# A change to a kernel

A Trainium2 kernel in Tile. Each change is traced through the code before it is run; then its result is given, and at the end why.

## The inputs

From the reference program:

~~~python
D_MODEL = 1024
BATCH = 1
SEQ = 1024
DEPTH = 1
GRID_W = 64
CTX_LEN = 256
MIX_WIDTH = D_MODEL
POOL_WIDTH = MIX_WIDTH // 2
N_POOL_GROUPS = 4
POOL_GROUP_DIM = POOL_WIDTH // N_POOL_GROUPS
POOL_WINDOWS = (2, 4, 8, 16)
ATTN_WIDTH = MIX_WIDTH - POOL_WIDTH
N_HEADS = 8
HEAD_DIM = ATTN_WIDTH // N_HEADS
NA_KH = 8
NA_KW = 16
NA_QB = 16
NA_KB = 32
NA_NCB = GRID_W // NA_QB
D_FF = 4 * D_MODEL
N_MOD = 6
EPS = 1e-6
kernel_name = 'hybrid_pool_natten_dit_block'
_drawn_inputs = setup_inputs
def setup_inputs(seed: int = 0) -> dict:
    key = jax.random.key(seed)
    ks = jax.random.split(key, 17)
    D = D_MODEL
    nrm = jax.random.normal
    return {
        'x': nrm(ks[0], (BATCH, SEQ, D), jnp.float32),
        'c': nrm(ks[1], (BATCH, D), jnp.float32),
        'ctx': nrm(ks[2], (BATCH, CTX_LEN, D), jnp.float32),
        'c_ctx': nrm(ks[3], (D,), jnp.float32),
        'w_mod': nrm(ks[4], (DEPTH, D, N_MOD * D), jnp.float32) * (0.5 * D ** -0.5),
        'b_mod': nrm(ks[5], (DEPTH, N_MOD * D), jnp.float32) * 0.02,
        'g_pre_mix': 1.0 + 0.1 * nrm(ks[6], (DEPTH, D), jnp.float32),
        'g_post_mix': 1.0 + 0.1 * nrm(ks[7], (DEPTH, D), jnp.float32),
        'g_pre_mlp': 1.0 + 0.1 * nrm(ks[8], (DEPTH, D), jnp.float32),
        'g_post_mlp': 1.0 + 0.1 * nrm(ks[9], (DEPTH, D), jnp.float32),
        'w_in': nrm(ks[10], (DEPTH, D, POOL_WIDTH + 3 * ATTN_WIDTH), jnp.float32) * D ** -0.5,
        'pool_w': nrm(ks[11], (DEPTH, N_POOL_GROUPS, POOL_GROUP_DIM, POOL_GROUP_DIM), jnp.float32) * POOL_GROUP_DIM ** -0.5,
        'pool_scale': 1.0 + 0.1 * nrm(ks[12], (DEPTH, POOL_WIDTH), jnp.float32),
        'rpb': 0.1 * nrm(ks[13], (DEPTH, N_HEADS, 2 * NA_KH - 1, 2 * NA_KW - 1), jnp.float32),
        'w_out': nrm(ks[14], (DEPTH, MIX_WIDTH, D), jnp.float32) * MIX_WIDTH ** -0.5,
        'w_mlp_in': nrm(ks[15], (DEPTH, D, D_FF), jnp.float32) * D ** -0.5,
        'w_mlp_out': nrm(ks[16], (DEPTH, D_FF, D), jnp.float32) * D_FF ** -0.5,
    }
def setup_inputs(seed=0):
    import zlib
    import numpy as np
    out = dict(_drawn_inputs(seed))
    spreads = {}
    factors = {'rpb': 8.0}
    for name, (base, spread) in spreads.items():
        noise = np.random.default_rng([zlib.crc32(name.encode()), seed]).standard_normal(out[name].shape)
        drawn = base * np.exp(spread * noise) if base else spread * noise
        out[name] = __import__('jax').numpy.asarray(drawn.astype(out[name].dtype))
    for name, factor in factors.items():
        out[name] = (out[name] * factor).astype(out[name].dtype)
    return out
~~~

## The kernel

This version passes the check below. Parts that the changes do not touch are left out, as marked.

~~~python
from contextlib import ExitStack, contextmanager
from itertools import chain, islice
import numpy as np
import concourse.bass as bass
import concourse.tile as tile
from concourse import mybir
from concourse.masks import make_identity
from concourse._compat import with_exitstack
F32 = mybir.dt.float32
F32R = mybir.dt.float32r
AF = mybir.ActivationFunctionType
ALU = mybir.AluOpType
PSUM = bass.MemoryType.PSUM
DRAM = bass.MemoryType.DRAM
P = 128
D = 1024
KT = D // P
SEQ = 1024
NT = SEQ // P
CTX = 256
GW = 64
NH = 8
HD = 64
# ... lines 24 to 28 left out
BIG = 3.0e38
QR, QC = 16, 8
NM = GW // QC
NLOC = 3 * P
NKEY = NLOC + CTX
# ... lines 34 to 65 left out
        of = w[:, :, :, :, q]
# ... lines 67 to 78 left out
def hybrid_block(ctx, tc, x, ctx_in, w_mod, mod_pages, w_u, b_mod, gp1, gp2, w_in, pool_w, rpb, w_out, w1, w2, vectors,
                 mask, edge, out):
    nc = tc.nc
    sub, mul, add = ALU.subtract, ALU.mult, ALU.add
    const = ctx.enter_context(tc.tile_pool(name="const", bufs=1))
    wraw = ctx.enter_context(tc.tile_pool(name="wraw", bufs=4))
    whl = ctx.enter_context(tc.tile_pool(name="whl", bufs=8))
# ... lines 86 to 90 left out
    def sm(name, n, bufs=1):
        return small.tile([P, n], F32, tag=name.split("_")[0], name=name, bufs=bufs)
# ... lines 93 to 108 left out
    tiles = lambda a: a.rearrange("(m p) d -> m p d", p=P)
# ... lines 110 to 117 left out
        nc.scalar.activation(junk, src, AF.Square, scale=D ** -0.5, accum_out=ms)
# ... lines 119 to 161 left out
    def add_to(to, more):
        nc.gpsimd.dma_start(to, more, accum_op=add)
# ... lines 164 to 171 left out
    def modulated(tmp, name, src, scale, shift, hi, lo, n, on_act=False, kept=None):
# ... lines 173 to 206 left out
    def mod_gate(name, acc, g, bank):
        nc.vector.tensor_tensor(acc[:, :256], mod_sums_of(name, acc, bank), g, mul)
# ... lines 209 to 217 left out
    ps_t = ctx.enter_context(tc.tile_pool(name="ps_t", bufs=2, space=PSUM))
    def lasting(name):
        return ps_t.tile([P, 512], F32, tag="T", name=name)
    sx = cst("sx", [P, KT])
    a2, s2 = cst("a2", [P, KT]), cst("s2", [P, KT])
    with tc.tile_pool(name="ps1", bufs=6, space=PSUM) as ps1, tc.tile_pool(name="tmp1", bufs=3) as tmp:
        def bank(name):
            if name[:2] == "pm" or name in ("pxt5", "pxb2", "pxb3", "pxb4", "pxb5", "pct2", "pct3"):
                return lasting(name)
            return ps1.tile([P, 512], F32, tag="mm", name=name)
# ... lines 228 to 281 left out
        def turned(to, n, k):
# ... lines 283 to 304 left out
        s1 = [cst(f"s1{v}", [P, KT]) for v in range(2)]
# ... lines 306 to 345 left out
        def latent_high(b, k, copy):
            h = hx[b][k] = page(f"hx{b}_{k}", F32R)
            src, scale, shift = xT[k][:, b * 512 : (b + 1) * 512], a1[0][:, k : k + 1], s1[0][:, k : k + 1]
# ... lines 349 to 359 left out
        def passes(b, js, k, n, of=None):
            if not pus[b]:
                pus[b] += [bank(f"pu{j}_{b}") for j in js]
            low, r = ((0, hx[b][k][:, :512]), (1, hx[b][k][:, :512]), (0, hx[b][k][:, 512:]))[n]
# ... lines 364 to 398 left out
        for _ in range(4):
# ... lines 400 to 518 left out
        pxb[1] = bank("pxb5")
# ... lines 520 to 569 left out
        def in_weights(name, raw, kk):
            return high_low(f"{name}{kk}", raw[kk], 1.0 if kk < 2 else -1.0)
        raw_k = [load(f"wk{kk}", pair(w_in, kk, 1024, 512)) for kk in range(KT // 2)]
# ... lines 573 to 577 left out
        def stored_sum(name, place, a, b):
            stored[name] = dram.tile([P, 4, 512], F32, tag=f"tok{name}", name=f"tok{name}")
            for i, (to, ai, bi) in enumerate(zip(quarter(place), quarter(a), quarter(b))):
                nc.vector.tensor_tensor(to, ai, bi, add)
                nc.sync.dma_start(stored[name][:, i], to)
# ... lines 583 to 592 left out
        def combined_more(n, block):
            for of in "KQ":
                add_to(combined[n, of], combined[block, of] if (block, of) in combined else weight_block(block, of))
# ... lines 596 to 601 left out
        for _ in stored_sum("S1", "A22", "A21", "A22"):
            pass
        for _ in stored_sum("S3", "A21", "A21", "A11"):
            pass
        combined_more("T1", "B11")
        sums = chain(stored_sum("S2", "A11", "A22", "A11"), stored_sum("S4", "A12", "A12", "A11"))
        for _ in islice(sums, 4):
            pass
        pus[1] += [bank(f"pu{j}_1") for j in (2, 3)]
        for k in range(2):
            some_sums(1, (2, 3), k)
        pct = [bank(f"pct{kk}") for kk in range(KT // 2)]
# ... lines 614 to 620 left out
        def context(k):
# ... lines 622 to 625 left out
            modulated(tmp, f"hc{k}", pct[k // 2][:, (k % 2) * 256 : (k % 2) * 256 + 256], a1[1][:, k : k + 1],
                      s1[1][:, k : k + 1], hi, lo, 256, on_act=True)
            hc.append((hi, lo, page_of[-1][:, o : o + 512]))
        page_of, raw_v = [], []
        for what, n in (("w", 0), ("c", 0), ("c", 1), ("s", 2), ("c", 2), ("c", 3), ("w", 1), ("c", 4), ("c", 5), ("w", 2),
# ... lines 631 to 636 left out
            else:
                for _ in islice(sums, n):
# ... lines 639 to 641 left out
        for _ in sums:
# ... lines 643 to 652 left out
        accs = {}
        kept_row = dram.tile([P, D], F32, tag="row", name="row")
        def mod_parts(name, c, n):
            accs[name] = mod_begin(name, c, page)
            yield
            for k in range(n):
                mod_add(accs[name], mod_part(name, c, k), sx, k)
                if name == "sh" and k == KT - 1:
                    nc.gpsimd.dma_start(kept_row, accs[name])
                yield
        def column_sums(name, acc, bank):
            nc.scalar.copy(acc[:, :256], mod_sums_of(name, acc, bank))
        def columns_of(name, to):
            nc.gpsimd.dma_start(to, gates[name].rearrange("o (k p) -> p (o k)", p=P))
        scale2 = cst("sc2", [P, KT])
        rest.append(mod_parts("sh", 3, KT))
        rest.append(mod_parts("sc", 4, KT // 2))
# ... lines 670 to 675 left out
        pwh, pwl = (tmp.tile([P, 512], F32R, tag=f"pw{n}", name=f"pw{n}", bufs=1) for n in "hl")
        dT = []
        def pooled(g, up):
            w = WINDOWS[g]
            lo, hi = w // 2, w - 1 - w // 2
            bufs = [page(f"sa{g}"), page(f"sb{g}")]
            cur, span, i = up, 1, 0
            while span < w:
                nxt = bufs[i % 2]
# ... lines 685 to 688 left out
            ed = tmp.tile([P, 16], F32, tag="ed", name=f"ed{g}", bufs=2)
# ... lines 690 to 697 left out
            dp = bufs[i % 2]
# ... lines 699 to 707 left out
        def difference(g):
            differences[g] = pooled(g, up[g]).rearrange("p (r m c) -> p m r c", r=QR, m=NM)
# ... lines 710 to 712 left out
        def context_keys(j, ks):
            if j not in pkc:
                pkc[j] = bank(f"pkc{j}")
            for k in ks:
                hi, lo = (wk(wgt, k, n, j * P, P) for n in range(2))
                products = [(pkc[j][:, :512], hi, hc[k][2]), (pkc[j][:, :CTX], lo, hc[k][0])]
                for n, (ps, w, h) in enumerate(products if k < KT - 1 else products[::-1]):
                    nc.tensor.matmul(ps, w, h, start=(k == 0 and n == 0), stop=(k == KT - 1 and n == 1))
        def context_kept(j):
            nc.scalar.copy(kc[:, j], pkc[j][:, :CTX])
# ... lines 723 to 731 left out
        for kk in range(KT // 2):
            wgt.append(in_weights("wv", raw_v, kk))
            if kk == 1:
# ... lines 735 to 739 left out
        mix = {n: [None] * 4 for n in ("A11", "A12", "A22", "S1", "S2", "S3", "S4")}
        def pool_out(g):
            y = pools[g] = page(f"y{g}")
            for b in range(2):
                ps = bank(f"py{g}_{b}")
# ... lines 745 to 747 left out
                nc.scalar.activation(y[:, b * 512 : (b + 1) * 512], ps, AF.Identity, scale=npcol[:, g : g + 1])
        def pool_mixed(g):
            mp = mix["A11"][g] = wraw.tile([P, 1024], F32R, tag="raw", name=f"mix0_{g}")
# ... lines 751 to 762 left out
        with tc.issue_after(last[ET.DVE]), tc.issue_after(last[ET.Activation]):
            for i in range(2):
                ps = bank(f"pvc{i}")
                token_group(ps, wgt, ctx_tok(i))
                nc.scalar.copy(vcp[:, i * 512 : (i + 1) * 512], ps)
# ... lines 768 to 774 left out
        rows_of = {n: [(hx[b][k][:, :512], hx[b][k][:, 512:]) for k in range(4 * kh, 4 * kh + 4)]
                   for n, b, kh in (("A11", 0, 0), ("A12", 0, 1), ("A22", 1, 1))}
        def token_raw(name):
            raw = [tmp.tile([P, 512], F32, tag="t", name=f"{name}r{i}", bufs=7) for i in range(4)]
# ... lines 779 to 794 left out
        def pair_split(i):
            n, of = pairs[i]
            scale = 1.0 if of == "K" else -HD ** -0.5
            weights[n, of] = high_low(f"w{of}{n}", raws.pop(i), scale if n == "B11" else -scale)
        rows = [("sc", 4, k) for k in range(4, KT)] + [("a", 2, k) for k in range(KT)]
        def row_load(i):
            raws[rows[i]] = mod_part(*rows[i])
        def row_sum(i):
            name, _, k = rows[i]
            if name not in accs:
                accs[name] = mod_begin(name, 2, page)
            mod_add(accs[name], raws.pop(rows[i]), sx, k)
        plan = ("ww", "wr", "wr", "wr", "r", "wr", "r", "wr", "r", "w", "", "wr", "", "wr", "r", "w", "r", "w", "", "w", "", "w")
        turns = {"w": iter([(pair_load, pair_split, i) for i in range(len(pairs))]),
                 "r": iter([(row_load, row_sum, i) for i in range(len(rows))])}
        ring = [next(turns[c]) for c in "".join(plan)]
        assert next(turns["r"], None) is None and next(turns["w"], None) is None
        loads, uses = iter(ring), iter(ring)
        def fetch(n=1):
            for get, _, i in islice(loads, n):
                get(i)
# ... lines 816 to 826 left out
        for n, m in enumerate((4, 5, 6, 7, 0, 1, 2, 3)):
            ps = bank(f"pv{m}")
            token_group(ps, wgt, lat_tok(m // 4, m % 4))
            nc.scalar.copy(vp[m // 2][:, (m % 2) * 512 : (m % 2) * 512 + 512], ps)
# ... lines 831 to 848 left out
            if n == 6:
# ... lines 850 to 852 left out
                sraw["S1"] = token_raw("S1")
        vb = [vp[m // 2][:, (m % 2) * 512 : (m % 2) * 512 + 512] for m in range(NM)]
        tabs, msk = [], []
        def mask_page():
            mskp = page("msk")[:, : 2 * NLOC]
            nc.sync.dma_start(mskp, mask)
            msk.append(mskp.rearrange("p (a i r c) -> p a i r c", a=2, i=3, r=QR))
        def tables(j):
            if j < 2:
                tabs.append([page(f"tab{j}{e}") for e in range(2)])
                for t in tabs[j]:
                    nc.gpsimd.memset(t[:, NLOC:NKEY], 0.0)
# ... lines 865 to 871 left out
            for e in range(2):
                uv = u[:, e, : QR * TC].rearrange("p (r c) -> p r c", c=TC)
                t = tabs[j % 2][e]
                for a, o in ((1, 0), (0, NKEY)):
# ... lines 876 to 882 left out
        def apart(src, hi, lo, pool):
# ... lines 884 to 886 left out
            (nc.scalar.copy if pool == "lo" else nc.gpsimd.tensor_copy)(hi, src)
# ... lines 888 to 890 left out
        def key_parts(j, b, spare=False, pool=False):
            if kparts[j] is None:
# ... lines 893 to 901 left out
        def result(of, j, b):
            if of == "K":
                if kT[j] is None:
                    kT[j] = page(f"kT{j}")
                return kT[j][:, b * 512 : (b + 1) * 512]
            if qT[j][b] is None:
# ... lines 908 to 911 left out
        operand = {"P1": ("A11", "B11"), "P2": ("A12", "B21"), "P6": ("S2", "T2"), "P5": ("S1", "T1"), "P3": ("S4", "B22"),
                   "P7": ("S3", "T3"), "P4": ("A22", "T4")}
        def kept_product(name, of, j, src):
# ... lines 915 to 917 left out
            if name == "P1":
                nc.scalar.copy(out(0, 1), src)
            elif name == "P2":
                nc.scalar.copy(out(0, 0), src)
# ... lines 922 to 927 left out
            elif name == "P7":
# ... lines 929 to 931 left out
        def half_product(name, of, j, banks):
            a, w = operand[name]
            seventh(banks[j], j, a, weights[w, of], name not in ("P2", "P3", "P4"))
        products = [(n, of) for n in ("P1", "P2", "P6", "P5", "P3") for of in "KQ"] + [("P7", "K"), ("P4", "K")]
        pool_order.__exit__(None, None, None)
        with in_order(ET.PE, ET.Pool, ET.Activation, ET.DVE, ET.SP) as pooling:
            banks = {of: [bank(f"p{of}{j}") for j in range(2)] for of in "KQ"}
            use(-1)
            for step, (n, of, j) in enumerate([(n, of, j) for n, of in products for j in range(2)]):
                half_product(n, of, j, banks[of])
                use(step)
                if step in (5, 9, 17):
                    name = {5: "S1", 9: "S4", 17: "S3"}[step]
                    parts = token_operand(name, sraw[name])
                if step in (5, 7, 9, 11, 17, 19):
                    next(parts)
                    next(parts)
                if step in (7, 11):
                    name = {7: "S4", 11: "S3"}[step]
                    sraw[name] = token_raw(name)
                if step == 14:
                    mask_page()
                if step == 20:
                    for _ in tables(0):
                        pass
                if step in (21, 22):
                    for g in range(2):
                        pool_mixed(2 * (step - 21) + g)
                kept_product(n, of, j, banks[of][j])
                if step == 10:
                    kcs += [page(f"kc{n}", F32R) for n in "hl"]
                    split(kcp, *kcs)
                if step == 22:
                    key_parts(0, 0, True)
    with (
        tc.tile_pool(name="ps_s", bufs=2, space=PSUM) as ps_s,
        tc.tile_pool(name="ps_o", bufs=1, space=PSUM) as ps_o,
        tc.tile_pool(name="att", bufs=1) as att,
# ... lines 970 to 976 stand in the diff
            j, m = units[i]
            inner = 0 < m < NM - 1
            n = NKEY if inner else 4 * P
            o = 1 if m == 0 else 0
            q = qparts[j, m // 4]
            ck = [a[:, j * CTX : (j + 1) * CTX] for a in kcs]
            cols = slice((m % 4) * P, (m % 4 + 1) * P)
            heads = [slice(e * HD, (e + 1) * HD) for e in range(2)]
            S = [ps_s.tile([P, 1024], F32, tag="S", name=f"S{j}_{m}_{e}") for e in range(2)]
            ts = slice((m - 1) * P, (m + 2) * P) if inner else slice((m + o - 1) * P, (m + o + 1) * P)
            local = [a[:, ts] for a in kparts[j]]
            parts = ((128, local), (512, ck)) if inner else ((0, ck), (256, local))
            for c0, k in parts:
                for n_q, n_k in ((0, 0), (0, 1), (1, 0)):
# ... lines 991 to 1015 stand in the diff
            sp = probs[i, e]
            nc.scalar.activation(sp, sp, AF.Exp, bias=least[i, e], scale=-1.0, accum_out=sums[i][:, e : e + 1])
        def share(i):
            ri = sm(f"ri_{i}", 2, 3)
            nc.vector.reciprocal(ri, sums[i])
            shares[i] = att.tile([P, P], F32, tag="ri", name=f"rb{i}", bufs=2)
# ... lines 1022 to 1030 stand in the diff
                for h, hs in enumerate(halves):
                    nc.tensor.transpose(to(h), src(hs), ident[hs, hs])
            both(lambda h: sides[h][:, :HD], lambda hs: shares[i][hs])
            for e in range(2 if inner else 0):
                both(lambda h: sides[h][:, (e + 1) * HD : (e + 2) * HD], lambda hs: probs[i, e][hs, 4 * P : 5 * P])
            for c in range(4):
                for e in range(2):
                    o = (4 * e + c) * HD
                    both(lambda h: t[h][:, o : o + HD], lambda hs: probs[i, e][hs, c * P : (c + 1) * P])
        def fifth_kept(i):
            n = (3 if 0 < units[i][1] < NM - 1 else 1) * HD
            fifths[i] = att.tile([P, 384], F32, tag="px", name=f"px{i}", bufs=4).rearrange("p (h t) -> p h t", h=2)
            for h in range(2):
                nc.scalar.copy(fifths[i][:, h, :n], sides[h][:, :n])
        def turn_kept(i, h, copy):
            if h == 0:
                turns[i] = page(f"pt{i}").rearrange("p (e i t) -> p e i t", e=2, i=4)
            copy(turns[i].rearrange("p e i t -> p (e i) t")[:, :, h * HD : (h + 1) * HD],
                 turned[i][h].rearrange("p (a t) -> p a t", a=8))
        def values(i):
            j, m = units[i]
            vc = [vcp[:, 0:512], vcp[:, 512:1024]]
            if 0 < m < NM - 1:
                vs = vb[m - 1 : m + 2] + vc
            else:
                o = 1 if m == 0 else 0
                vs = vc + vb[m + o - 1 : m + o + 1]
            cols = slice((i % 2) * P, (i % 2 + 1) * P)
            for c, v in enumerate(vs):
                for e in range(2):
                    f = (2 * j + e) * HD
                    nc.tensor.matmul(pa[e * HD : (e + 1) * HD, cols], v[:, f : f + HD],
                                     turns[i][:, e, c] if c < 4 else fifths[i][:, :, (e + 1) * HD : (e + 2) * HD],
                                     start=(c == 0), stop=(c == len(vs) - 1))
        def weighed(i):
            j, m = units[i]
            if m == 0:
                heads[j] = page(f"f{j}")
            to = heads[j].rearrange("p (m h t) -> p m h t", h=2, t=HD)[:, m, ::-1, ::-1]
            nc.vector.tensor_tensor(to, pa[:, (i % 2) * P : (i % 2 + 1) * P].rearrange("p (h t) -> p h t", h=2),
                                    fifths[i][:, :, :HD], mul)
# ... lines 1072 to 1078 stand in the diff
                apart(src, hi, lo, True)
                return
            nc.scalar.copy(hi, src)
            lows.append(lambda: nc.vector.tensor_tensor(lo, src, hi.bitcast(F32), sub))
        def low():
            while lows:
                lows.pop(0)()
        def mixed_split(j, pool=False):
            mp = mix["A12"][j] = page(f"mix0_{4 + j}", F32R)
            high(heads[j][:, :512], mp[:, :512], mp[:, 512:], pool)
        def weight_split(n, pool=False):
            kk, cs = kks[n // 2], slice(n % 2 * 512, n % 2 * 512 + 512)
            if n % 2 == 0:
                wo[kk] = [whl.tile([P, 1024], F32R, tag="hl", name=f"wo0_{kk}{x}") for x in "hl"]
            hi, lo = wo[kk]
            high(raw_o[0, kk][:, cs], hi[:, cs], lo[:, cs], pool)
        def weight_load(h, kk):
            raw_o[h, kk] = page(f"wor{h}_{kk}")
            nc.sync.dma_start(raw_o[h, kk].rearrange("p (a f) -> p a f", a=2), pair(w_out, kk, h * 512, 512))
        ssm = [sm(f"ssm{h}", NT) for h in range(2)]
        mp1 = {}
        def out_sums(ps, a, w, t, begin):
            for k in range(4):
                mp = mix[a][k]
                three(ps, mp[:, t * P : (t + 1) * P], mp[:, 512 + t * P : 512 + (t + 1) * P],
                      wk(w, k, 0, 0, 512), wk(w, k, 1, 0, 512), begin and k == 0, k == 3, more=not begin)
# ... lines 1105 to 1110 left out
        def out_operand(name, k, src):
            mp = mix[name][k] = page(f"{name}_{k}", F32R)
            split(src, mp[:, :512], mp[:, 512:])
        def halves_of(name):
            both = [page(f"{name}{i}") for i in range(2)]
            return [both[t // 2][:, (t % 2) * 512 : (t % 2) * 512 + 512] for t in range(4)]
        both = [page(f"ss{i}") for i in range(2)]
        sa2 = [both[k // 2][:, (k % 2) * 512 : (k % 2) * 512 + 512] for k in range(4)]
        s3, s1a = [p[:, :512] for p in pools], [p[:, 512:] for p in pools]
        def out_load(name, row, col, pool=None):
            raw = page(name) if pool is None else pool.tile([P, 1024], F32, tag="raw", name=name)
            nc.sync.dma_start(halved(raw), out_block(row, col))
            return raw
        halved = lambda t: t.rearrange("p (a f) -> p a f", a=2)
        out_block = lambda kk, col: pair(w_out, kk, col * 512, 512)
        first_pool = in_order(ET.Pool)
        first_pool.__enter__()
        last_queries = [bank(f"pqv{j}") for j in range(2)]
        with in_order(ET.PE, ET.Activation, ET.DVE, ET.SP) as projected:
            def last_query(n, j):
                half_product(n, "Q", j, last_queries)
                kept_product(n, "Q", j, last_queries[j])
            query_parts(0, 0, True)
            key_parts(0, 1)
            query_parts(1, 0, True, True)
            with tc.issue_after(pooling[ET.Pool]):
# ... lines 1137 to 1143 stand in the diff
            table = [None] + [tables(j) for j in (1, 2, 3)]
            built = lambda j: next(table[j])
            out_of = lambda n: mod_out(n, accs[n])
            jobs = {0: [(built, 1), (key_parts, 1, 0), (key_parts, 1, 1)], 1: [(built, 1)], 2: [(built, 1)], 3: [(built, 1)],
                    4: [(built, 1)], 5: [(out_of, "a")], 6: [(out_of, "sc")], 7: [(query_parts, 1, 1, True, True)],
                    8: [(mixed_split, 0, True)], 9: [(built, 2), (out_of, "sh")],
                    10: [(columns_of, "sc", scale2), (built, 2)], 12: [(columns_of, "sh", s2), (built, 2)],
                    13: [(built, 2), (built, 2)], 14: [(query_parts, 3, 0, False, True)],
                    16: [(mixed_split, 1, True)], 17: [(query_parts, 2, 1, True, True)],
                    18: [(built, 3), (key_parts, 3, 0, False, True)], 20: [(built, 3), (built, 3)],
# ... lines 1154 to 1236 stand in the diff
            t2 = [out_load(f"to2_{kk}w", kk, 1, wraw) for kk in (2, 3)]
            t4 = [out_load(f"to4_{kk}w", kk, 0, wraw) for kk in (2, 3)]
            for i in range(2):
                add_to(t2[i], t1[i])
            add_to(heads[3][:, :512], sa2[3])
            for i in range(2):
                add_to(halved(t3[i]), out_block(i, 1))
            for i in range(2):
                add_to(t4[i], t2[i])
            first_pool.__exit__(None, None, None)
            wt1 = [high_low(f"to1_{t}", t1[t]) for t in range(2)]
            junk = lambda t: att.tile([P, NKEY], F32, tag="sp", name=f"jo0_{t}", bufs=6)[:, :512]
            out_operand("S2", 0, sa2[0])
            out_kept(0, 0, x[0], junk(0))
            out_operand("S2", 1, sa2[1])
            out_operand("S1", 3, s1a[3])
            out_kept(0, 1, x[1], junk(1))
            out_operand("S2", 2, sa2[2])
            out_operand("S2", 3, sa2[3])
            for t in (2, 3):
                out_kept(0, t, x[t], junk(t))
    with tc.tile_pool(name="ps2", bufs=6, space=PSUM) as ps2:
      def bank(name):
          if (name[:3] in ("phv", "pyi") or name in ("poz_0", "poz_1") or name[:2] == "px" and name[-2:] in ("_3", "_7")
                  or name in ("pyy_3", "pyv_3", "pyz_3")):
              return lasting(name)
          return ps2.tile([P, 512], F32, tag="mm", name=name)
      with ExitStack() as tmp2:
        tmp = tmp2.enter_context(tc.tile_pool(name="tmp2", bufs=4))
        out_weights = lambda name, raw: [high_low(f"{name}_{i}", r) for i, r in enumerate(raw)]
        def out_junk(h, t):
            return tmp.tile([P, 512], F32, tag="t", name=f"jo{h}_{t}")
        def out_less(h, t, a, b):
            c = tmp.tile([P, 512], F32, tag="z", name=f"co{h}_{t}", bufs=7)
# ... lines 1271 to 1279 left out
        def out_bank_sums(name, a, w):
            ps = [bank(f"{name}_{t}") for t in range(4)]
            for t in range(4):
                out_sums(ps[t], a, w, t, True)
# ... lines 1284 to 1297 left out
        def row_squared(t):
            root[t] = sm(f"sx_{t}", 1, 4)
# ... lines 1300 to 1306 left out
        s5, u2 = halves_of("so5_"), s1
        with tc.issue_after(projected[ET.DVE]), tc.issue_after(projected[ET.Activation]), in_order(ET.Activation, ET.DVE) as added:
            z = out_bank_sums("poz", "S1", wt1)
            wt2 = out_weights("to2", t2)
            y = out_bank_sums("poy", "S2", wt2)
            for k in range(4):
                out_operand("S4", k, heads[k][:, :512])
                if k == 1:
                    nc.scalar.copy(s5[0], z[0])
            for k in range(4):
                out_operand("S3", k, s3[k])
                if k < 3:
                    nc.scalar.copy(s5[k + 1], z[k + 1])
            wb22 = out_weights("bo22", b22)
            for t in range(4):
                out_operand("A22", t, heads[t][:, 512:])
                nc.vector.tensor_tensor(u2[t], y[t], u2[t], add)
                nc.vector.tensor_tensor(s5[t], u2[t], s5[t], sub)
            wt3 = out_weights("to3", t3)
            for t in range(4):
                row_load(t)
                out_sums(z[t], "S4", wb22, t, False)
# ... lines 1329 to 1357 left out
        less_a2, less_s2 = sm("na2", 8), sm("ns2", 8)
# ... lines 1359 to 1364 left out
        def transposed(kp):
            pts = []
            for o in range(2):
                k = 2 * kp + o
                pt = bank(f"px0_{k}")
# ... lines 1370 to 1373 left out
        def normal_pair(kp, pts):
            f = page(f"nf0_{kp}")
            a, d = a2, s2
            for o, pt in enumerate(pts):
                k = 2 * kp + o
                nc.scalar.activation(f[:, o * 512 : (o + 1) * 512], pt, AF.Identity, bias=d[:, k : k + 1],
                                     scale=a[:, k : k + 1])
            return f
        def side_pair(b, kp):
            pts = [bank(f"px{b}_{2 * kp + h}") for h in range(2)]
            for o in range(2):
                ks = slice((2 * kp + o) * P, (2 * kp + o + 1) * P)
                for i in range(4):
                    at = (4 * o + i) * HD
                    for h in range(2):
                        hs = slice(h * HD, (h + 1) * HD)
                        nc.tensor.transpose(pts[h][:, at : at + HD], mp1[4 * b + i][hs, ks], ident[hs, hs])
            return pts
        def normal_sides(b, kp, pts, on_dve):
# ... lines 1393 to 1395 left out
            for h in range(2):
                for o in range(2):
                    k = 2 * kp + o
                    to, pt = by_side[:, o, h], pts[h][:, o * 256 : (o + 1) * 256].rearrange("p (i t) -> p i t", i=4)
                    if h == on_dve:
                        nc.vector.tensor_scalar(to, pt, a[:, k : k + 1], d[:, k : k + 1], mul, add)
                    else:
                        nc.scalar.activation(to, pt, AF.Identity, bias=d[:, k : k + 1], scale=a[:, k : k + 1])
# ... lines 1404 to 1417 left out
        def last_product():
            for t in range(2):
                out_sums(v[t], "A22", wt4, t, False)
# ... lines 1421 to 1426 left out
            out_sums(v[2], "A22", wt4, 2, False)
# ... lines 1428 to 1432 left out
            out_sums(v[3], "A22", wt4, 3, False)
# ... lines 1434 to 1480 left out
        def second_steps(b12, b22):
            b21 = [plain[0, 2 + kp] for kp in range(2)]
            t1, t2 = [[page(f"t{i}_{kp}") for kp in range(2)] for i in (1, 2)]
            source = {"T1": t1, "T2": t2, "T3": b12, "T4": b21, "B22": b22}
            def combined(kp):
                nc.vector.tensor_tensor(t1[kp], b12[kp], plain[0, kp], add)
                add_to(b12[kp], b22[kp])
                nc.vector.tensor_tensor(t2[kp], b22[kp], t1[kp], add)
                add_to(b21[kp], t2[kp])
# ... lines 1490 to 1499 left out
        hidd = {n: [dram.tile([P, 1024], F32, tag=f"hd{n}_{g}", name=f"hd{n}_{g}") for g in range(NPAIR // 2)]
                for n in ("A11", "A12", "A22", "S1", "S2", "S3")}
        hidq = [dram.tile([P, 4, 1024], F32, tag=f"hq{h}", name=f"hq{h}") for h in range(2)]
        s1d = [dram.tile([P, 512], F32, tag=f"s1_{p}", name=f"s1_{p}") for p in range(SPILLED)]
        NG = NPAIR // 2
        blocks = lambda v: v.rearrange("p (a f) -> p a f", a=4)
        def weight_parts(p, which):
            if which == ("A11", "A12"):
# ... lines 1508 to 1517 left out
            for n in which:
                if n == "S2":
                    combined("S1", a[1, 0], a[1, 1], add)
                    combined("S2", made["S1"], a[0, 0], sub)
# ... lines 1522 to 1525 left out
                k = {"A11": (0, 0), "A12": (0, 1), "A22": (1, 1)}.get(n)
# ... lines 1527 to 1535 left out
        def part(name):
            return tmp.tile([P, 512], F32, tag="z", name=name, bufs=7)
# ... lines 1538 to 1549 left out
        def defer(f, *args):
            if fixed:
                later.append(lambda: f(*args))
            else:
                f(*args)
        def keep(name, p, src):
            nc.scalar.dma_start(kept(name, p), src)
        def early_sequence():
            for p in range(0, EARLY, 2):
                both = [weight_parts(q, ("A11", "A12")) for q in (p, p + 1) if q < EARLY]
# ... lines 1560 to 1562 left out
        def sequence():
            for p in range(NPAIR):
                yield from weight_parts(p, ("S2", "S1", "S3", "S4", "A22") if p < EARLY else
                                        ("A11", "S2", "S1", "S3", "A12", "S4", "A22"))
        coming_parts, ready = chain(early_sequence(), sequence()), []
        def more():
            ready.extend(islice(coming_parts, 1))
# ... lines 1570 to 1573 left out
        def first_kept(p, x):
            if p in (EARLY - 2, EARLY - 1):
                o = (p - EARLY + 2) * 512
                s1 = two_sums[:, o : o + 512]
            else:
                s1 = part(f"s1_{p}")
            nc.scalar.copy(s1, x)
            if p < SPILLED:
                nc.scalar.dma_start(s1d[p], s1)
            return s1
        def first_sum(p):
            x = bank(f"phx{p}")
            step(x, "B11", True)
            return x, first_kept(p, x)
        def second_kept(p, x):
            r11 = part(f"r11_{p}")
            if p < 4:
                nc.scalar.activation(r11, x, AF.Relu)
                def square():
                    nc.vector.tensor_tensor(r11, r11, r11, mul)
                    behind.append(lambda: keep("A11", p, r11))
                behind.append(square)
            else:
                squared(x, r11)
                defer(keep, "A11", p, r11)
# ... lines 1599 to 1602 left out
        def combine_hidden(p, r11, r21, r22, sa, sb):
# ... lines 1604 to 1606 left out
            defer(keep, "S1", p, sa[:, :512])
# ... lines 1608 to 1616 left out
        def block_pair(p, ahead, final=False):
            sa, sb = page(f"sa{p}"), page(f"sb{p}")
            if p < EARLY:
                s1, r11 = early[p], sb[:, 512:]
                nc.sync.dma_start(r11, kept("A11", p))
            else:
                x, s1 = first_sum(p)
            if p < SPILLED:
                u2 = s1 = spilled.pop()
            else:
                u2 = part(f"u2_{p}")
            y = bank(f"phy{p}")
            step(y, "T2", True)
            nc.vector.tensor_tensor(u2, y, s1, add)
            z = bank(f"phz{p}")
            step(z, "T1", True)
            c22 = part(f"c22_{p}")
            nc.scalar.copy(c22, z)
            ahead()
            v = bank(f"phv{p}")
# ... lines 1637 to 1673 left out
        t1, t2 = {}, {}
# ... lines 1675 to 1683 left out
        def hidden(name, g, early=False):
            if early:
                r = wraw.tile([P, 1024], F32, tag="raw", name=f"hr{name}_{g}")
            else:
                r = tmp.tile([P, 1024], F32, tag="h", name=f"hr{name}_{g}", bufs=4)
            nc.sync.dma_start(r, hidd[name][g])
            return split_pages(f"hh{name}_{g}", r)
        def operands(name, g, made=None):
            made = made or high_low
            if name == "P1":
                t1[g] = columns(page(f"b11_{g}"), 0, 0, g)
# ... lines 1695 to 1699 left out
            if name == "P6":
                b12, b22 = wcols("b12", 0, 1, g), wcols("b22", 1, 1, g)
# ... lines 1702 to 1722 left out
        INNER = ("M1", "M5", "M6", "M4", "M2", "M3", "M7")
        kept_raw, combine = {}, nc.vector.tensor_tensor
        def inner_raw(name, left, r, c, h, at=None):
            if at is None:
                at = tmp.tile([P, 1024], F32, tag="h", name=name, bufs=4) if left else wraw.tile([P, 1024], F32, tag="raw", name=name)
# ... lines 1728 to 1759 left out
        inner = iter([(n, h) for n in INNER for h in range(2)])
# ... lines 1761 to 1774 left out
        with tc.issue_after(added[ET.DVE]), tc.issue_after(added[ET.Activation]), in_order(ET.Activation, ET.DVE) as first_part:
            last_product()
            stepwise.append(True)
            between, xs, ending = row_steps(), {}, None
# ... lines 1779 to 1809 left out
        with tc.issue_after(first[ET.PE]), in_order(ET.PE, ET.Activation, ET.DVE, ET.SP):
            block_pair(NPAIR - 1, prepare, final=True)
            tmp2.close()
            tmp = tmp2.enter_context(tc.tile_pool(name="tmp3", bufs=4))
            def four(name):
                return [bank(f"{name}_{t}") for t in range(4)]
            def halves(name):
                both = [page(f"{name}{i}") for i in range(2)]
                return [both[t // 2][:, (t % 2) * 512 : (t % 2) * 512 + 512] for t in range(4)]
# ... lines 1819 to 1900 left out
            for name, g in items[: items.index(("P6", 0))]:
                if name in INNER:
                    inner_group(name, g)
                elif name == "P1":
                    if g == 1:
                        gain = mod_gain(gp2, page("gpb")[:, :256], nc.gpsimd)
# ... lines 1907 to 1910 left out
                    if g == NG - 1:
                        s1 = halves("s1")
# ... lines 1913 to 1959 left out
            late = [made["P4", g] for g in range(NG // 2, NG)]
# ... lines 1961 to 1983 left out
def kernel(x, c, ctx, c_ctx, w_mod, b_mod, g_pre_mix, g_post_mix, g_pre_mlp, g_post_mlp,
# ... lines 1985 to 2001 left out
    args = [nc.dram_tensor(f"in_{n}", a.shape, mybir.dt.from_np(a.dtype), kind="ExternalInput").ap()
            for n, a in ins.items()]
    args.append(nc.dram_tensor("out_0", (SEQ, D), F32, kind="ExternalOutput").ap())
# ... lines 2005 to 2008 left out
~~~

## The check

Each version is built for the chip and then run in the instruction-level simulator with its race detector on. The run must end, and the outputs must be finite and agree with the reference within bounds. A version can fail by a data race, a semaphore race, a deadlock, NaN or inf, wrong values, a read of memory that it has not written, or a refusal by the build. The simulator fills memory that was never written with NaN and refuses most reads of bytes that still belong to an earlier tile. Tile gives a tile its slot at its first write; tiles of one tag take their slots in the order in which the code first writes them, while other ready work may be reordered; a deadlock over slots is found when the kernel is built.

## Change 1, to the kernel above

~~~diff
--- before.py
+++ after.py
@@ -970,7 +970,7 @@
     ):
         bank = lasting
         units = [(j, m) for j in range(4) for m in range(NM)]
-        probs, least, sums, shares, turns, turned, fifths, heads = {}, {}, {}, {}, {}, {}, {}, {}
+        probs, least, sums, shares, turns, turned, fifths, heads, scored = {}, {}, {}, {}, {}, {}, {}, {}, {}
         pa, pz = (ps_o.tile([P, 512], F32, tag=n, name=n) for n in ("pa", "pz"))
         sides = (pa[:, 256:448], pz[:, :192])
         def scores(i):
@@ -991,25 +991,29 @@
                     for e, hs in enumerate(heads):
                         nc.tensor.matmul(S[e][:, c0 : c0 + k[0].shape[1]], q[n_q][hs, cols], k[n_k][hs],
                                          start=(n_q + n_k == 0), stop=(n_q == 1))
+            scored[i] = S
+        def biased(i, e):
+            j, m = units[i]
+            inner = 0 < m < NM - 1
+            n, o, S = NKEY if inner else 4 * P, 1 if m == 0 else 0, scored[i]
             halves = lambda a: a.rearrange("p (a b) -> p a b", a=2)
-            for e in range(2):
-                t = tabs[j % 2][e]
-                sp = att.tile([P, NKEY], F32, tag="sp", name=f"sp{j}_{m}_{e}", bufs=6)[:, :n]
-                if inner:
-                    s, bt, to = S[e][:, 128:768], t[:, :NKEY], sp
+            t = tabs[j % 2][e]
+            sp = att.tile([P, NKEY], F32, tag="sp", name=f"sp{j}_{m}_{e}", bufs=6)[:, :n]
+            if inner:
+                s, bt, to = S[e][:, 128:768], t[:, :NKEY], sp
+            else:
+                s, to = halves(S[e][:, 0:512]), halves(sp)
+                if o:
+                    bt = halves(t[:, 2 * P : 8 * P])[:, :, P:]
                 else:
-                    s, to = halves(S[e][:, 0:512]), halves(sp)
-                    if o:
-                        bt = halves(t[:, 2 * P : 8 * P])[:, :, P:]
-                    else:
-                        bt = halves(t[:, NLOC : NLOC + 512])
-                nm = sm(f"nm_{i}_{e}", 1, 6)
-                nc.vector.tensor_tensor_reduce(out=to, in0=s, in1=bt, scale=1.0, scalar=BIG, op0=add, op1=ALU.min,
-                                               accum_out=nm)
-                probs[i, e] = sp
-                least[i, e] = nm
-                if e == 0 and i > 0:
-                    share(i - 1)
+                    bt = halves(t[:, NLOC : NLOC + 512])
+            nm = sm(f"nm_{i}_{e}", 1, 6)
+            nc.vector.tensor_tensor_reduce(out=to, in0=s, in1=bt, scale=1.0, scalar=BIG, op0=add, op1=ALU.min,
+                                           accum_out=nm)
+            probs[i, e] = sp
+            least[i, e] = nm
+            if e == 0 and i > 0:
+                share(i - 1)
         def exps(i, e):
             if e == 0:
                 sums[i] = sm(f"su_{i}", 2, 4)
@@ -1022,9 +1026,10 @@
             (nc.gpsimd if i < N - 1 else nc.vector).tensor_copy(
                 shares[i].rearrange("p (e t) -> p e t", e=2),
                 ri.rearrange("p (e o) -> p e o", o=1).to_broadcast([P, 2, HD]))
-        def turn(i):
+        def turn(i, t=None):
             inner = 0 < units[i][1] < NM - 1
-            t = [bank(f"T{i}_{h}") for h in range(2)]
+            if t is None:
+                t = [bank(f"T{i}_{h}") for h in range(2)]
             turned[i] = t
             halves = [slice(h * HD, (h + 1) * HD) for h in range(2)]
             def both(to, src):
@@ -1072,7 +1077,7 @@
         N = len(units)
         kks = (0, 1, 2, 3)
         raw_o, wo = {}, {}
-        LOADS, HALVES = (16, 20, 26, 28), (None, None, None, None, 32, 33, 33, 34)
+        LOADS = (16, 20, 26, 28)
         lows = []
         def high(src, hi, lo, pool=False):
             if pool:
@@ -1137,7 +1142,7 @@
                 for k in range(4):
                     add_to(s3[k], s1a[k])
             last_query("P7", 0)
-            last_query("P7", 1)
+            fillers = {0: [("P7", 1)], 1: [("P4", 0), ("P4", 1)]}
             def right_added(j):
                 add_to(s1a[j], heads[j][:, 512:])
                 add_to(sa2[j], heads[j][:, 512:])
@@ -1154,83 +1159,106 @@
                     21: [(built, 3), (built, 3)], 22: [(key_parts, 3, 1, False, True)], 24: [(mixed_split, 2, True)],
                     25: [(query_parts, 3, 1, False, True)], 26: [(weight_split, 0, True)], 28: [(weight_split, 1, True)],
                     29: [(weight_split, 2, True)], 30: [(weight_split, 3, True)]}
-            for i in range(N + 4):
+            rest_of_bank = lambda name: pz[:, 256:]
+            for i in range(N):
                 if i in LOADS:
                     weight_load(0, kks[LOADS.index(i)])
-                if i == N:
-                    t1 = [out_load(f"to1_{kk}w", kk, 1) for kk in (0, 1)]
-                    b22 = [out_load(f"bo22_{kk}w", kk, 1) for kk in (2, 3)]
-                    t3 = [out_load(f"to3_{kk}w", kk, 1) for kk in (2, 3)]
-                    for to, kk in zip(t1, (0, 1)):
-                        add_to(halved(to), out_block(kk, 0))
                 if i == N - 2:
                     G1 = gate_page("a")
                 if i > 3:
                     weighed(i - 4)
-                    if i > N and i % 8 == 3:
-                        right_added(i // 8 - 1)
-                rest_of_bank = lambda name: pz[:, 256:]
                 if i == 0:
                     gain = mod_gain(gp1, att.tile([P, 256], F32, tag="gp", name="gpa"), nc.sync)
                 if i == 4:
-                    mod_gate("a", accs["a"], gain, rest_of_bank)
                     accs["sh"] = page("accsh2")
                     nc.sync.dma_start(accs["sh"], kept_row)
-                if i == 5:
-                    column_sums("sc", accs["sc"], rest_of_bank)
                 if i == 8:
                     column_sums("sh", accs["sh"], rest_of_bank)
                 if i in (5, 6):
                     for k in (2 * i - 10, 2 * i - 9):
                         nc.sync.dma_start(sa2[k], s3[k])
                 low()
-                if i == N:
-                    mixed_split(3)
-                for n, at in enumerate(HALVES):
-                    if at == i:
-                        weight_split(n)
-                if i < N:
-                    scores(i)
-                    if 8 < i and i % 8 == 3:
-                        right_added(i // 8 - 1)
-                    if 8 < i and i % 8 == 7:
-                        add_to(heads[i // 8 - 1][:, :512], sa2[i // 8 - 1])
-                    for f, *args in jobs.get(i, ()):
-                        f(*args)
-                else:
-                    t = i - N
-                    if t == 0:
-                        x, s1 = [], halves_of("so1_")
-                    if t % 2 == 0:
-                        xs = ps_s.tile([P, 1024], F32, tag="S", name=f"pox{t}")
-                        x += [xs[:, :512], xs[:, 512:]]
-                    out_sums(x[t], "A11", wo, t, True)
-                    nc.scalar.copy(s1[t], x[t])
-                if 1 < i <= N + 1:
+                scores(i)
+                biased(i, 0)
+                if i < N - 1:
+                    biased(i, 1)
+                if 8 < i and i % 8 == 3:
+                    right_added(i // 8 - 1)
+                if 8 < i and i % 8 == 7:
+                    add_to(heads[i // 8 - 1][:, :512], sa2[i // 8 - 1])
+                for f, *args in jobs.get(i, ()):
+                    f(*args)
+                if i > 1:
                     turn(i - 2)
                     fifth_kept(i - 2)
-                if i < N:
-                    exps(i, 0)
-                if 1 < i <= N + 1:
+                if i == N - 1:
                     turn_kept(i - 2, 0, nc.scalar.copy)
-                if i < N:
-                    exps(i, 1)
+                    turn_kept(i - 2, 1, nc.vector.tensor_copy)
+                    biased(i, 1)
+                exps(i, 0)
+                if 1 < i < N - 1:
+                    turn_kept(i - 2, 0, nc.scalar.copy)
+                exps(i, 1)
                 if i == 0:
                     key_parts(2, 0, True, "lo")
                     key_parts(2, 1, True, "lo")
                     query_parts(2, 0, False, "lo")
-                if 1 < i <= N + 1:
+                if 1 < i < N - 1:
                     turn_kept(i - 2, 1, nc.vector.tensor_copy)
-                if i < 2:
-                    last_query("P4", i)
-                if i == N:
-                    share(i - 1)
-                if 2 < i <= N + 2:
+                if i == 2:
+                    mod_gate("a", accs["a"], gain, rest_of_bank)
+                    column_sums("sc", accs["sc"], lambda name: pa[:, :256])
+                for filler in fillers.get(i, ()):
+                    last_query(*filler)
+                if i > 2:
                     values(i - 3)
                 if i == 1:
                     query_parts(0, 1)
-                if i > N:
-                    out_operand("S1", i - N - 1, s1a[i - N - 1])
+            values(N - 3)
+            x, s1 = [], halves_of("so1_")
+            def first_sums(t):
+                if t % 2 == 0:
+                    xs = ps_s.tile([P, 1024], F32, tag="S", name=f"pox{t}")
+                    x.extend([xs[:, :512], xs[:, 512:]])
+                out_sums(x[t], "A11", wo, t, True)
+                nc.scalar.copy(s1[t], x[t])
+            t1 = [out_load(f"to1_{kk}w", kk, 1) for kk in (0, 1)]
+            b22 = [out_load(f"bo22_{kk}w", kk, 1) for kk in (2, 3)]
+            t3 = [out_load(f"to3_{kk}w", kk, 1) for kk in (2, 3)]
+            for to, kk in zip(t1, (0, 1)):
+                add_to(halved(to), out_block(kk, 0))
+            weighed(N - 4)
+            low()
+            mixed_split(3)
+            weight_split(4)
+            share(N - 1)
+            first_sums(0)
+            weighed(N - 3)
+            low()
+            turn(N - 2)
+            fifth_kept(N - 2)
+            late = ps_s.tile([P, 1024], F32, tag="S", name="Tlate")
+            turn(N - 1, [late[:, :512], late[:, 512:]])
+            turn_kept(N - 2, 0, nc.scalar.copy)
+            turn_kept(N - 2, 1, nc.vector.tensor_copy)
+            fifth_kept(N - 1)
+            turn_kept(N - 1, 0, nc.scalar.copy)
+            turn_kept(N - 1, 1, nc.vector.tensor_copy)
+            weight_split(5)
+            weight_split(6)
+            first_sums(1)
+            low()
+            out_operand("S1", 0, s1a[0])
+            for i in (N - 2, N - 1):
+                values(i)
+                weighed(i)
+            right_added(3)
+            weight_split(7)
+            first_sums(2)
+            low()
+            out_operand("S1", 1, s1a[1])
+            first_sums(3)
+            out_operand("S1", 2, s1a[2])
             low()
             for t in range(4):
                 out_sums(x[t], "A12", [wo[2], wo[3]], t, False)
~~~

### Trace

1. The diff, hunk by hunk.
- `scored` dict added; `pa`, `pz`, `sides` unchanged.
- `scores(i)` is cut after the matmuls; the table add with minimum, `sp`, `nm` and `share(i - 1)` move to `biased(i, e)`.
- `turn(i, t=None)` may take foreign PSUM slices instead of two tag "T" banks.
- `HALVES` removed.
- `last_query("P7", 1)` moves to the end of i=0, and `("P4", 0)` from i=0 to i=1.
- The loop is cut to `range(N)`, N=32. `mod_gate("a")` moves from i=4 to i=2; `column_sums("sc")` moves from i=5 to i=2 and into `pa[:, :256]`. At i=31 `turn_kept(29)` precedes `biased(31, 1)`.
- The four tail trips are unrolled, with a third kind of tag "S" tile, `Tlate`.

2. `biased`: does it see the same names? `n, o, S = NKEY if inner else 4 * P, 1 if m == 0 else 0, scored[i]` parses as three values. `halves`, `t`, `s`, `bt`, `to` are all set inside. `scores` keeps its own `o` for `ts`. Shapes at m=0: `s` is [P,2,256] and `bt` is [P,2,256], from 768 columns halved to 384 and cut at 128. Operands are one PSUM and one SBUF tensor on the vector engine, which is legal. Every trip calls e=0 and e=1 once, 31 included.

3. Tag "sp", 6 slots. At trip i, sp(i,0) and sp(i,1) are written while i-1 and i-2 are live, so 6. The sp of i-3 were last read by `turn(i - 3)` at trip i-1. At i=31 sp(31,1) comes even later. The later `junk(0)` takes a slot freed by `turn(29)`. Six suffice.

4. Tag "ri", 2 slots. `share(31)` runs in the tail before `turn(30)`; live are rb30 and rb31. rb29 was read by `turn(29)` at i=31, earlier on PE. `share(31)` reads `sums[31]`, which both `exps(31, ·)` have filled. Tag "px", 4 slots: after `weighed(28)` and `weighed(29)` only 30 and 31 are added.

5. Tag "S", 2 slots of two banks. The tail writes pox0, then Tlate, then pox2. pox0 takes the slot of S31_0, read by `biased(31, 0)`. Tlate takes that of S31_1, read by `biased(31, 1)`. pox0 stays live past the A12 sums. pox2 (`first_sums(2)`) needs Tlate freed by `turn_kept(31, 0)` and `(31, 1)`, both issued before it and for the data they read dependent only on `turn(31)`. No cycle. `late[:, :512]` and `late[:, 512:]` are one bank each, and `rearrange("p (a t) -> p a t", a=8)` on 512 columns gives t=64.

6. Tag "T", 2 slots. The two `pqv` tiles hold both until `last_query("P4", 1)` at i=1; `turn(0)` comes at i=2. `turn(30)` waits for `turn_kept(29)`, issued at i=31. `turn(31)` no longer needs the tag.

7. Delayed queries: is a result read early? In the seven-product scheme P7 and P4 feed only the second row block (b=1): P7 both column halves, P4 the first. `query_parts(2, 0)` at i=0 concerns b=0. `query_parts(0, 1)` at i=1 stands after `for filler in fillers.get(i, ())`, so P7 and P4 for j=0 are done. `(1, 1)` is at 7, `(2, 1)` at 17, `(3, 1)` at 25. In bank pqv1 the order P7 (begin), keep, P4 (no begin) is unchanged, and the keep's read orders the P4 write. The insides of `kept_product` for P7 are left out.

8. Does holding the S3 and T3 operands longer lock the page slots? At i=0 `built(1)`, `key_parts(1, ·)` and `query_parts(2, 0)` may ask for pages that S3 still holds. The release is the P7 j=1 matmul, which on PE follows only `scores(0)`. `scores(0)` needs key and query parts made before the loop. The matmul does not need ACT or DVE work of i=0, so a page wait there resolves. A22 and T4 are released at i=1 by P4 j=1, as before. P4 j=1 needs the keep of P7 j=1, now last in i=0 on ACT/DVE, whose page requests before it can wait on S3, which the P7 j=1 matmul releases. The page slot count is left out.

9. Moved sums at i=2. `accs["a"]` and `accs["sc"]` were completed by the row sums in the previous block; `gain` was made at i=0. `pa[:, :256]` has no earlier value: the first `values(0)` is at i=3. `turn(0)` has filled `pa[:, 256:448]`, and `fifth_kept(0)` reads it before the new sums. A `first_mm` there clears bits of the bank, not data, as the Trainium skill's "PSUM — Partial Sum Buffer" says, so no finished data is lost, and no group is open in `pa` at i=2. `values(0)` waits for the ACT copy. `out_of("a")` at 5 and `out_of("sc")` at 6 follow.

10. `values(29)` now precedes `weighed(28)`. Do they share columns? 29 uses 128:256 and 28 uses 0:128. The start flag clears bits only, and group 28 was complete. The bank-level dependency keeps the DVE read from meeting the PE write in one bank, so there is no collision. Then `weighed(29)` precedes `values(31)`, and `weighed(30)` reads 0:128 after `values(30)`. `fifth_kept(30)` reads `sides` before `turn(31)` overwrites it.

11. Removed `HALVES`. Splits 4, 5, 6, 7 are all called; `raw_o[0, 2]` and `[0, 3]` are loaded at 26 and 28. `high` defers the low part: split 4 and `mixed_split(3)` are flushed after `weighed(29)`, 5 and 6 after `first_sums(1)`, 7 after `first_sums(2)`. `first_sums` reads only `wo[0]` and `wo[1]`, split with `pool=True` by i=30. `mixed_split(3)` reads units 24 to 27, the last weighed at i=31. The A12 sums follow every flush. Tag "hl" then holds 8 `wo` tiles, as before.

12. Tail pages. `S1_0` is now written before `values(30)` in the code, while pt30 and pt31 are both live. Can it wait for ever? `values(30)` on PE follows `first_sums(1)` and needs `turn_kept(30)` and `fifth_kept(30)`, both ahead of `S1_0` on ACT/DVE. It frees pt30 without `S1_0`, leaving the earlier count. `S1_1` and so1_1 come after `values(31)`, which is easier than before.

13. `right_added(3)` follows `weighed(31)`, so `heads[3][:, 512:]` (units 28 to 31) is whole; `S1_0` to `S1_2` use s1a[0..2], added at i=11, 19 and 27. `x.extend` and `s1` bind before the calls.

14. Weighing: no fault was met. The riskiest new access is the reuse of an S slot as Tlate then pox2, closed by `turn_kept(N - 1, 1, nc.vector.tensor_copy)` standing before `first_sums(2)`. What remains is page pressure around the delayed P7, whose pool size is unprinted. The forecast is a pass.

Verdict before the run: it passes the check (chance of passing: 85 in 100).

### Result

The version passed the check. It also gave the right result on a Trainium2 chip.

## Why change 1 passed

A near version deadlocked:

~~~text
DeadlockException: Deadlock detected!
Tile T0_1_2263 (needed by I-2267, InstMatmult from kernel.py::1037) is waiting for a slot of tag 'T' of pool 'ps_t' (bufs=2); all of that tag's slots are held by T0_0_2262, pqv1_2100.
If the tiles on a line above must be live at the same time, raise bufs= for their tag or give some of them another tag.
  line 2033, in kernel: with tile.TileContext(nc) as tc:
~~~

From that version to this one:

~~~diff
--- before.py
+++ after.py
@@ -1143,5 +1143,5 @@
                     add_to(s3[k], s1a[k])
             last_query("P7", 0)
-            fillers = {0: ("P7", 1), 1: ("P4", 0), 2: ("P4", 1)}
+            fillers = {0: [("P7", 1)], 1: [("P4", 0), ("P4", 1)]}
             def right_added(j):
                 add_to(s1a[j], heads[j][:, 512:])
@@ -1171,9 +1171,6 @@
                     gain = mod_gain(gp1, att.tile([P, 256], F32, tag="gp", name="gpa"), nc.sync)
                 if i == 4:
-                    mod_gate("a", accs["a"], gain, rest_of_bank)
                     accs["sh"] = page("accsh2")
                     nc.sync.dma_start(accs["sh"], kept_row)
-                if i == 5:
-                    column_sums("sc", accs["sc"], rest_of_bank)
                 if i == 8:
                     column_sums("sh", accs["sh"], rest_of_bank)
@@ -1209,6 +1206,9 @@
                 if 1 < i < N - 1:
                     turn_kept(i - 2, 1, nc.vector.tensor_copy)
-                if i in fillers:
-                    last_query(*fillers[i])
+                if i == 2:
+                    mod_gate("a", accs["a"], gain, rest_of_bank)
+                    column_sums("sc", accs["sc"], lambda name: pa[:, :256])
+                for filler in fillers.get(i, ()):
+                    last_query(*filler)
                 if i > 2:
                     values(i - 3)
~~~

The tight place is tag "T" of pool `ps_t`, which has `bufs=2`. The delayed query sums sit in `last_queries = [bank(f"pqv{j}") for j in range(2)]`, and `bank = lasting` puts both in that tag. `turn(i - 2)` first runs at i=2 and writes `T0_0` and `T0_1`, so both query banks must be finished by then.

This version has `fillers = {0: [("P7", 1)], 1: [("P4", 0), ("P4", 1)]}`. The last write and read of `pqv1` come at the end of i=1, before `turn(0)` in the code.

The near version had `2: ("P4", 1)`, run after `turn(0)` in trip 2. The message shows the result: `T0_1` waits while `T0_0` and `pqv1` hold both slots. `pqv0` had been released, so `T0_0` got its slot. `pqv1` still needed a P4 product that the code placed behind the transposes; that PE order closes the cycle is the likely reading of `in_order(ET.PE, ...)`, whose body is not printed.

The slot count comes from the code and the message. The other lines of the small diff move `mod_gate` and `column_sums` to i=2; the message does not concern them. There `pa[:, :256]` is free, because `values(0)` first runs at i=3.

The trace in hindsight. The forecast was right. Step 6 decided it: two slots of tag "T", both held by the `pqv` tiles until `last_query("P4", 1)` at i=1, with `turn(0)` at i=2. The near version's message confirms that count.

Step 9 is false in part: "`turn(0)` has filled `pa[:, 256:448]`". Unit 0 has m=0, so `inner` is false, and `turn(0)` writes only the first `HD` columns of each side, `pa[:, 256:320]` and `pz[:, :64]`; `fifth_kept(0)` reads the same 64. The conclusion of the step stands, since neither range meets `pa[:, :256]` or `pz[:, 256:]`.

Steps 7 and 8 rested on left-out lines: the inside of `kept_product` for P7 and the page slot count. The pass settles both doubts for the build and the simulator.

To carry over. When work that holds slots of a small tag is postponed into a loop under `in_order`, find the first trip that writes a new tile of that tag and check that the last write and read of each old tile whose slot it needs stand before it in the code.
